# A change to a kernel

A Trainium2 kernel in Tile for eight cores. Each change is traced through the code before it is run; then its result is given, and at the end why.

## The inputs

From the reference program:

~~~python
D_MODEL = 1024
BATCH = 1
SEQ = 1024
DEPTH = 1
SSM_GROUP = 16
SSM_WIDTH = D_MODEL // 2
SSM_GROUPS = SSM_WIDTH // SSM_GROUP
SSM_STATE = 64
CONV_WIDTH = D_MODEL
CONV_K = 3
D_FF = 4 * D_MODEL
NORM_EPS = 1e-6
DT_MIN = 1e-3
DT_MAX = 1e-1
SPLIT_SIZES = (SSM_WIDTH, CONV_WIDTH, CONV_WIDTH, CONV_WIDTH, D_MODEL, D_MODEL)
IN_COLS = sum(SPLIT_SIZES)
SPLIT_POINTS = tuple(int(v) for v in np.cumsum(SPLIT_SIZES)[:-1])
kernel_name = "hybrid_s5_shortconv_gated_block"
~~~

The reference program's inputs, by name, type and shape, before any split over the cores:

~~~text
x: bfloat16 [1, 1024, 1024]
norm_mix_g: bfloat16 [1, 1024]
w_in: bfloat16 [1, 1024, 5632]
b_in: bfloat16 [1, 5632]
lam_re: bfloat16 [1, 32, 64]
lam_im: bfloat16 [1, 32, 64]
log_dt: bfloat16 [1, 32]
ssm_b_re: bfloat16 [1, 32, 64, 16]
ssm_b_im: bfloat16 [1, 32, 64, 16]
ssm_c_re: bfloat16 [1, 32, 16, 64]
ssm_c_im: bfloat16 [1, 32, 16, 64]
ssm_d: bfloat16 [1, 512]
w_glu_a: bfloat16 [1, 512, 1024]
w_glu_b: bfloat16 [1, 512, 1024]
conv_w: bfloat16 [1, 3, 1024]
conv_b: bfloat16 [1, 1024]
w_conv_out: bfloat16 [1, 1024, 1024]
w_out: bfloat16 [1, 1024, 1024]
norm_mlp_g: bfloat16 [1, 1024]
w_ff1: bfloat16 [1, 1024, 4096]
w_ff2: bfloat16 [1, 4096, 1024]
norm_final_g: bfloat16 [1024]
~~~

## The kernel

This version passes the check below. Lines that stand in the diff are not repeated here, as marked.

~~~python
import contextlib
import concourse.bass as bass
import concourse.tile as tile
from concourse import mybir
from concourse.libnrt import (
    PhysicalAddress,
    get_dma_mask_from_physical,
    logical_to_physical_core_id,
)
from concourse.masks import make_identity
BF = mybir.dt.bfloat16
F32 = mybir.dt.float32
AF = mybir.ActivationFunctionType
OP = mybir.AluOpType
POOL = mybir.EngineType.Pool
EPS = 1e-6
# ... lines 17 to 24 stand in the diff
    return {
        "lam_re": (None, every, None),
        "lam_im": (None, every, None),
        "log_dt": (None, every),
        "ssm_b_re": (None, every, None, None),
        "ssm_b_im": (None, every, None, None),
        "ssm_c_re": (None, every, None, None),
        "ssm_c_im": (None, every, None, None),
        "ssm_d": (None, every),
        "conv_w": (None, None, every),
        "conv_b": (None, every),
        "w_ff1": (None, None, "hbm"),
        "w_ff2": (None, "hbm", None),
    }
def _peer(arm, rank):
    lg = arm.logical - arm.logical % 8 + rank
    phys = logical_to_physical_core_id(lg, arm.node_id_4, trn_type="TRN2")
    pa = PhysicalAddress.from_phys(phys)
    return pa, get_dma_mask_from_physical(arm.pa.phys, phys)
def kernel(tc: tile.TileContext, ins: dict, outs: list) -> None:
    nc = tc.nc
# ... lines 46 to 52 stand in the diff
        contextlib.ExitStack() as early_stack,
    ):
        early = early_stack.enter_context(tc.tile_pool(name="early", bufs=1))
        def T(name, shape, dt=BF):
            return (sb if name in KEEP else early).tile(shape, dt, name=name)
# ... lines 58 to 126 stand in the diff
        w_o = T("w_o", [128, 8, 1024])
        w_f1 = T("w_f1", [128, 8, 2048])
        for dst, name in ((w_gb, "w_glu_b"), (w_ga, "w_glu_a")):
            src = ins[name][0].rearrange("(r g a) d -> g r a d", r=8, g=4)
            for gi in range(4):
                sy.dma_start(out=dst[:, gi, :], in_=src[gi])
        for dst, name, n in ((w_co, "w_conv_out", 8), (w_o, "w_out", 8)):
            src = ins[name][0].rearrange("(k p) d -> p k d", p=128)
            for k in range(n):
                sy.dma_start(out=dst[:, k, :], in_=src[:, k, :])
        src = ins["w_ff1"][0].rearrange("(k p) f -> p k f", p=128)
        for q in range(2):
            for k in range(8):
                sy.dma_start(out=w_f1[:, k, 1024 * q : 1024 * q + 1024], in_=src[:, k, 1024 * q : 1024 * q + 1024])
        z_mine = T("z_mine", [128, 4, 128])
        z_all = T("z_all", [128, 4, 128])
        c_mine = T("c_mine", [128, 8, 128])
        c_all = T("c_all", [128, 8, 128])
        g_mine = T("g_mine", [128, 2, 8, 128])
        g_all = T("g_all", [128, 8, 2, 128])
        V0, V1, V2, V3, V4, V5, V6, V7, NK = 0, 9, 18, 26, 34, 42, 50, 51, 52
        kv = T("kv", [128, NK], F32)
        ph = T("ph", [128, NK], F32)
        cidx = T("cidx", [128, 128], F32)
        iota = lambda o, pat, base: g.iota(o, pattern=pat, base=base, channel_multiplier=0, allow_small_or_imprecise_dtypes=True)
        iota(kv[:, 0:18].rearrange("p (a b) -> p a b", a=2), [[0, 2], [1, 9]], 0)
        iota(kv[:, 18:34].rearrange("p (a b) -> p a b", a=2), [[0, 2], [1, 8]], 1)
        iota(kv[:, 34:50].rearrange("p (a b) -> p a b", a=2), [[0, 2], [-1, 8]], 7)
        v.memset(kv[:, 50:52], 1.0)
        iota(cidx[:], [[1, 128]], 0)
        phases = [(0.25, 0.5), (0.5, 0.75), (0.5, 0.25), (0.75, 0.5), (0.25, 0.0), (0.5, 0.25), (0.25, 0.25), (0.0, 0.0)]
        edges = [V0, V1, V2, V3, V4, V5, V6, V7, NK]
        for i, (a, b) in enumerate(phases):
            v.memset(ph[0:64, edges[i] : edges[i + 1]], a)
            v.memset(ph[64:128, edges[i] : edges[i + 1]], b)
        W2PI = 6.28317
        ph2 = T("ph2", [128, 2], F32)
        rb = T("rb", [128, 2], F32)
        v.memset(ph2[:, 0:1], 0.25)
        v.memset(ph2[0:64, 1:2], 0.0)
        v.memset(ph2[64:128, 1:2], 0.5)
        v.tensor_scalar(out=rb[:], in0=ph2[:], scalar1=W2PI, scalar2=None, op0=OP.mult)
        zwin = T("zwin", [128, 4, 240])
        g.memset(zwin[:], 0.0)
        vbuf = T("vbuf", [128, 10, 128])
# ... lines 172 to 202 stand in the diff
                    te.transpose(pt[:, j, :], x_nat[:, t0 + j, 128 * k : 128 * k + 128], ident[:])
                if k % 2 == 0:
                    s.activation(xT[:, k, t0 : t0 + 4, :], pt[:], AF.Copy, scale=g_mix(k))
                else:
                    v.tensor_scalar(out=xT[:, k, t0 : t0 + 4, :], in0=pt[:], scalar1=g_mix(k), scalar2=None, op0=OP.mult)
        fl = lambda t: t[:].rearrange("p a b c -> p (a b c)")
        fl3 = lambda t: t.rearrange("p a b -> p (a b)")
        dt_t = T("dt_t", [128, 4], F32)
        lrdt = T("lrdt", [128, 4], F32)
        theta = T("theta", [128, 4], F32)
        turns = T("turns", [128, 4], F32)
        f1 = T("f1", [128, 4], F32)
        f8 = T("f8", [128, 4], F32)
        f8r = T("f8r", [128, 4], F32)
        cyc = T("cyc", [128, 4, NK], F32)
        cyr = T("cyr", [128, 4, NK], F32)
        ex = T("ex", [128, 4, NK], F32)
        pwr = T("pwr", [128, 4, NK], F32)
        rho = T("rho", [128, 4], F32)
        base = T("base", [128, 4, 128], F32)
        rot = T("rot", [128, 2, 4, 128], F32)
        decay = T("decay", [128, 4, 128], F32)
        wn = T("wn", [128, 4, 8, 16])
        ca = T("ca", [128, 4, 9, 16])
        cas = T("cas", [128, 4, 8, 16])
        def ssm_angles():
            s.activation(dt_t[:], ldt[:], AF.Exp)
            v.tensor_tensor(out=theta[:], in0=lam_im, in1=dt_t[:], op=OP.mult)
            v.tensor_tensor(out=lrdt[:], in0=lam_re, in1=dt_t[:], op=OP.mult)
            v.tensor_scalar(out=turns[:], in0=theta[:], scalar1=1.0 / TWO_PI, scalar2=MAGIC, op0=OP.mult, op1=OP.add)
            v.tensor_scalar(out=turns[:], in0=turns[:], scalar1=-MAGIC, scalar2=None, op0=OP.add)
            C1, C2 = 6.28125, 0.0019350051879882812
            C3 = TWO_PI - C1 - C2
            red = theta
            for c in (C1, C2, C3):
                v.scalar_tensor_tensor(out=red[:], in0=turns[:], scalar=-c, in1=red[:], op0=OP.mult, op1=OP.add)
            v.tensor_scalar(out=f1[:], in0=red[:], scalar1=1.0 / TWO_PI, scalar2=-0.5, op0=OP.mult, op1=OP.max)
            v.tensor_scalar(out=f1[:], in0=f1[:], scalar1=0.5, scalar2=8.0, op0=OP.min, op1=OP.mult)
            v.tensor_scalar(out=f8r[:], in0=f1[:], scalar1=MAGIC, scalar2=None, op0=OP.add)
            v.tensor_scalar(out=f8r[:], in0=f8r[:], scalar1=-MAGIC, scalar2=None, op0=OP.add)
            v.tensor_sub(f8[:], f1[:], f8r[:])
            v.tensor_scalar(out=f1[:], in0=f1[:], scalar1=0.125, scalar2=None, op0=OP.mult)
            bc = lambda t: t[:].unsqueeze(2).to_broadcast([128, 4, NK])
            kb = lambda t: t[:].unsqueeze(1).to_broadcast([128, 4, NK])
            v.tensor_tensor(out=cyc[:], in0=bc(f1), in1=kb(kv), op=OP.mult)
            v.tensor_tensor(out=ex[:], in0=bc(lrdt), in1=kb(kv), op=OP.mult)
            v.tensor_tensor(out=cyc[:], in0=cyc[:], in1=kb(ph), op=OP.add)
            v.tensor_scalar(out=cyr[:], in0=cyc[:], scalar1=MAGIC, scalar2=None, op0=OP.add)
            v.scalar_tensor_tensor(out=cyc[:], in0=cyr[:], scalar=-MAGIC, in1=cyc[:], op0=OP.add, op1=OP.subtract)
            s.activation(ex[:], ex[:], AF.Exp)
            s.activation(rho[:], lrdt[:], AF.Exp, scale=8.0)
            fb = f8[:].unsqueeze(2).to_broadcast([128, 4, 128])
            cb = cidx[:].unsqueeze(1).to_broadcast([128, 4, 128])
            g.tensor_tensor(out=base[:], in0=fb, in1=cb, op=OP.mult)
            s.activation(cyc[:], cyc[:], AF.Sin, scale=-6.2831845)
            v.tensor_tensor(out=pwr[:], in0=cyc[:], in1=ex[:], op=OP.mult)
            for i in range(2):
                e = v if i == 0 else v
                e.tensor_scalar(out=rot[:, i], in0=base[:], scalar1=ph2[:, i : i + 1], scalar2=MAGIC, op0=OP.add, op1=OP.add)
                e.scalar_tensor_tensor(out=rot[:, i], in0=rot[:, i], scalar=-MAGIC, in1=base[:], op0=OP.add, op1=OP.subtract)
                s.activation(rot[:, i], rot[:, i], AF.Sin, scale=-W2PI, bias=rb[:, i : i + 1])
            g.tensor_copy(decay[:], rho[:].unsqueeze(2).to_broadcast([128, 4, 128]))
            g.memset(decay[:, :, 0:1], 0.0)
        def ssm_matrices():
            er = T("er", [128, 4, 2], F32)
            q = T("q", [128, 4, 2], F32)
            q2 = T("q2", [128, 4, 2], F32)
            den = T("den", [128, 4], F32)
            dn2 = T("dn2", [128, 4], F32)
            v.tensor_tensor(out=den[:], in0=lam_re, in1=lam_re, op=OP.mult)
            v.tensor_tensor(out=dn2[:], in0=lam_im, in1=lam_im, op=OP.mult)
            v.tensor_tensor(out=den[:], in0=den[:], in1=dn2[:], op=OP.add)
            v.reciprocal(den[:], den[:])
            v.tensor_scalar(out=pwr[:, :, V6 : V6 + 1], in0=pwr[:, :, V6 : V6 + 1], scalar1=-1.0, scalar2=None, op0=OP.add)
            v.tensor_tensor(out=er[:], in0=pwr[:, :, V6 : V6 + 2], in1=den[:].unsqueeze(2).to_broadcast([128, 4, 2]), op=OP.mult)
            v.tensor_tensor(out=q[:], in0=er[:], in1=lam_re.unsqueeze(2).to_broadcast([128, 4, 2]), op=OP.mult)
            v.tensor_tensor(out=q2[:], in0=er[:], in1=lam_im.unsqueeze(2).to_broadcast([128, 4, 2]), op=OP.mult)
            v.tensor_tensor(out=q[:, :, 0], in0=q[:, :, 0], in1=q2[:, :, 1], op=OP.add)
            v.tensor_tensor(out=q[:, :, 1], in0=q[:, :, 1], in1=q2[:, :, 0], op=OP.subtract)
            bb = T("bb", [128, 2, 4, 16], F32)
            bt = T("bt", [128, 2, 4, 16], F32)
            qb = lambda i: q[:, :, i].unsqueeze(1).unsqueeze(3).to_broadcast([128, 2, 4, 16])
            v.tensor_tensor(out=bb[:], in0=ynat[:], in1=qb(0), op=OP.mult)
            v.tensor_tensor(out=bt[:], in0=ynat[:], in1=qb(1), op=OP.mult)
            v.tensor_tensor(out=bb[:, 0], in0=bb[:, 0], in1=bt[:, 1], op=OP.subtract)
# ... lines 288 to 309 stand in the diff
                te.matmul(ps[:], w_in[:, k, col : col + 128], xT[:, k, 4 * half : 4 * half + 4, :], start=k == 0, stop=k == 7)
            return ps
# ... lines 312 to 338 stand in the diff
                for k in range(8):
                    te.matmul(psu[:, t, :], xT[:, k, t, :], w_in[:, k, 0:64], start=k == 0, stop=k == 7)
            u_nat = T("u_nat", [128, 4, 8, 16])
            v.tensor_tensor(
                out=u_nat[:],
                in0=psu[:].rearrange("p t (g a) -> p g t a", g=4),
                in1=b_u[:].rearrange("p (g a) -> p g a", g=4).unsqueeze(2).to_broadcast([128, 4, 8, 16]),
                op=OP.add,
            )
            ptu = PS("tp", [128, 4, 128], BF, 2)
            for gi in range(4):
                te.transpose(ptu[:, gi, :], u_nat[:, gi].rearrange("p t a -> p (t a)"), ident[:])
            uT = T("uT", [128, 4, 128])
            v.tensor_copy(uT[:], ptu[:])
            wT = T("wT", [128, 4, 128])
            wTs = T("wTs", [128, 4, 128])
            ptw = PS("tp", [128, 4, 128], BF, 2)
            for gi in range(4):
                te.transpose(ptw[:, gi, :], wn[:, gi].rearrange("p t a -> p (t a)"), ident[:])
            v.tensor_copy(wT[:], ptw[:])
            v.tensor_copy(wTs[:, :, 0:64], ptw[:, :, 64:128])
            v.tensor_copy(wTs[:, :, 64:128], ptw[:, :, 0:64])
            dl = T("dl", [128, 4, 128])
            psd = PS("mm", [128, 4, 128], F32, 6)
            for gi in range(4):
                for t in range(8):
                    te.matmul(
                        psd[:, gi, 16 * t : 128],
                        zwin[:, gi, 112 - 16 * t : 240 - 16 * t],
                        ca[:, gi, 0 : 8 - t, :].rearrange("p k a -> p (k a)"),
                        start=t == 0,
                        stop=t == 7,
                    )
            for gi in range(4):
                v.scalar_tensor_tensor(out=dl[:, gi, :], in0=ident[:], scalar=dcol[:, gi : gi + 1], in1=psd[:, gi, :], op0=OP.mult, op1=OP.add)
            psw = PS("mm", [128, 4, 128], F32, 6)
            psx = PS("mm", [128, 4, 128], F32, 6)
            for gi in range(4):
                te.matmul(psw[:, gi, :], wT[:, gi, :], uT[:, gi, :], start=True, stop=True)
            for gi in range(4):
                te.matmul(psx[:, gi, :], wTs[:, gi, :], uT[:, gi, :], start=True, stop=True)
            f3 = lambda t: t.rearrange("p a b -> p (a b)")
            v1 = T("v1", [128, 4, 128], F32)
            v2 = T("v2", [128, 4, 128], F32)
            st = T("st", [128, 4, 128], F32)
            v.tensor_tensor(out=f3(v1[:]), in0=f3(psw[:]), in1=f3(rot[:, 0]), op=OP.mult)
            v.tensor_tensor(out=f3(v2[:]), in0=f3(psx[:]), in1=f3(rot[:, 1]), op=OP.mult)
            v.tensor_tensor(out=f3(v1[:]), in0=f3(v1[:]), in1=f3(v2[:]), op=OP.add)
            v.tensor_tensor_scan(out=f3(st[:]), data0=f3(decay[:]), data1=f3(v1[:]), initial=0.0, op0=OP.mult, op1=OP.add)
            p1 = T("p1", [128, 4, 128])
            p2 = T("p2", [128, 4, 128])
            v.tensor_tensor(out=f3(p1[:]), in0=f3(st[:]), in1=f3(rot[:, 0]), op=OP.mult)
            v.tensor_tensor(out=f3(p2[:]), in0=f3(st[:]), in1=f3(rot[:, 1]), op=OP.mult)
            psy = PS("mm", [128, 4, 128], F32, 6)
            for gi in range(4):
                te.matmul(psy[:, gi, :], dl[:, gi, :], uT[:, gi, :], start=True, stop=False)
                te.matmul(psy[:, gi, 1:128], ca[:, gi, 1:9, :].rearrange("p k a -> p (k a)"), p1[:, gi, 0:127], start=False, stop=False)
                te.matmul(psy[:, gi, 1:128], cas[:, gi].rearrange("p k a -> p (k a)"), p2[:, gi, 0:127], start=False, stop=True)
            s.activation(f3(z_mine[:]), f3(psy[:]), AF.Gelu_apprx_tanh)
            inc = cc.remote_dma_broadcast_einops(z_all[:], z_mine[:], remote_sem=s_z, rearrange="R (S a) g c -> S (R a) g c")
            cc.wait_inc(s_z, inc, acquire=[z_all[:]])
            conv_in(0)
            conv_in(1)
# ... lines 402 to 410 stand in the diff
            gates(1)
            inc = cc.remote_dma_broadcast_einops(g_all[:], g_mine[:], remote_sem=s_g, rearrange="R p i S c -> S p R i c")
            cc.wait_inc(s_g, inc, acquire=[g_all[:]])
            xg = T("xg", [128, 8, 128])
            for b in range(2):
                pt = PS("tp", [128, 4, 128], BF, 2)
                for j in range(4):
                    k = 4 * b + j
                    te.transpose(pt[:, j, :], x_own[:, 0, 128 * k : 128 * k + 128], ident[:])
                for j in range(4):
                    k = 4 * b + j
                    v.tensor_scalar(out=xg[:, k, :], in0=pt[:, j, :], scalar1=g_mlp(k), scalar2=None, op0=OP.mult)
        early_stack.close()
        early = early_stack.enter_context(tc.tile_pool(name="late", bufs=1, reuse_waits="tile"))
        w_f2 = T("w_f2", [128, 16, 1024])
        src = ins["w_ff2"][0].rearrange("(k p) d -> p k d", p=128)
        for k in range(16):
# ... lines 428 to 444 stand in the diff
            for b in range(2):
                psa = PS("mm", [128, 4, 128], F32, 6)
                psb = PS("mm", [128, 4, 128], F32, 6)
                for ps, w in ((psb, w_gb), (psa, w_ga)):
                    for j in range(4):
                        c0 = 512 * b + 128 * j
                        for k in range(4):
                            te.matmul(ps[:, j, :], w[:, k, c0 : c0 + 128], z_all[:, k, :], start=k == 0, stop=k == 3)
                sg = T("sg%d" % b, [128, 4, 128])
                s.activation(f3(sg[:]), f3(psb[:]), AF.Sigmoid)
                a = slice(4 * b, 4 * b + 4)
                v.tensor_tensor(out=sg[:], in0=sg[:], in1=gall[:, a, :], op=OP.mult)
                v.tensor_tensor(out=ya[:, a, :], in0=sg[:], in1=psa[:], op=OP.mult)
            for b in range(2):
                psc = PS("mm", [128, 4, 128], F32, 6)
                for j in range(4):
                    c0 = 512 * b + 128 * j
                    for k in range(8):
                        te.matmul(psc[:, j, :], w_co[:, k, c0 : c0 + 128], c_all[:, k, :], start=k == 0, stop=k == 7)
                a = slice(4 * b, 4 * b + 4)
                yb = T("yb%d" % b, [128, 4, 128], F32)
# ... lines 466 to 477 stand in the diff
                s.activation(mo[:, 4 * b : 4 * b + 4, :], pso[:], AF.Copy)
            for arm in tc.SwitchCoreId([POOL], n=256):
# ... lines 480 to 545 stand in the diff
~~~

## The check

Each version is built for the chip and then run in the instruction-level simulator with its race detector on. The run must end, and the outputs must be finite and agree with the reference within bounds. A version can fail by a data race, a semaphore race, a deadlock, NaN or inf, wrong values, a read of memory that it has not written, or a refusal by the build. The simulator fills memory that was never written with NaN and refuses most reads of bytes that still belong to an earlier tile. Tile gives a tile its slot at its first write; tiles of one tag take their slots in the order in which the code first writes them, while other ready work may be reordered; a deadlock over slots is found when the kernel is built.

## Change 1, to the kernel above

~~~diff
--- before.py
+++ after.py
@@ -17,8 +17,8 @@
 MAGIC = 12582912.0
 TWO_PI = 6.283185307179586
 KEEP = {
-    "x_own", "cols", "g_fin", "w_ga", "w_gb", "w_co", "w_o", "w_f1", "z_mine", "z_all",
-    "c_mine", "c_all", "g_mine", "g_all", "xg", "ident", "pw_exp",
+    "x_own", "cols", "g_fin", "w_ga", "w_gb", "w_co", "w_o", "w_f1", "x_tl", "pairs", "z_mine", "z_all",
+    "c_mine", "c_all", "g_mine", "g_all", "xg", "ident", "sqrt_eps",
 }
 def input_shard_spec():
     every = ("core_a", "core_b", "hbm")
@@ -46,7 +46,7 @@
     out = outs[0]
     v, s, g, te, sy = nc.vector, nc.scalar, nc.gpsimd, nc.tensor, nc.sync
     pid = sy.partition_id()
-    pid_a = s.partition_id()
+    pid_g = g.partition_id()
     with (
         tc.tile_pool(name="sb", bufs=1) as sb,
         tc.tile_pool(name="ps", bufs=1, space=bass.MemoryType.PSUM) as pp,
@@ -58,69 +58,69 @@
         ident = T("ident", [128, 128])
         make_identity(nc, ident[:])
         pw_exp = T("pw_exp", [128, 4], F32)
+        warm = T("warm", [128, 512])
+        v.memset(warm[:], 0.0)
         v.memset(pw_exp[:], -0.5)
+        psw_ = pp.tile([128, 512], F32, name="mm", tag="mm", bufs=6)
+        for i in range(13):
+            te.matmul(psw_[:], warm[:, 0:128], warm[:], start=True, stop=True)
+        s.activation(warm[:, 0:1], warm[:, 0:1], AF.Exp)
+        pairs = T("pairs", [128, 128], F32)
+        for n in range(2):
+            v.tensor_tensor(out=pairs[:, 64 * n : 64 * n + 64], in0=ident[:, 0:64], in1=ident[:, 64:128], op=OP.add)
+        sqrt_eps = T("sqrt_eps", [128, 1], F32)
+        v.memset(sqrt_eps[:], EPS)
         x_nat = T("x_nat", [128, 8, 1024])
         w_in = T("w_in", [128, 8, 704])
-        NR = 37
-        rows = T("rows", [NR, 128])
+        rows = T("rows", [16, 128])
+        rowt = T("rowt", [21, 128])
         ldt = T("ldt", [128, 4])
         cnat = T("cnat", [64, 2, 2, 64])
         ynat = T("ynat", [128, 2, 4, 16])
         b_u = T("b_u", [128, 64])
         x_own = T("x_own", [128, 1, 1024])
-        g_fin = T("g_fin", [128, 1024])
+        g_fin = T("g_fin", [128, 512])
         xsrc = ins["x"][0].rearrange("(c t) d -> c t d", t=8)
         wsrc = ins["w_in"][0].rearrange("(k p) f -> p k f", p=128)
-        def load_x(t):
-            sy.dma_start(out=x_nat[:, t, :], in_=xsrc[:, t, :])
+        def load_x(t, n=1):
+            sy.dma_start(out=x_nat[:, t : t + n, :], in_=xsrc[:, t : t + n, :])
         load_x(0)
         for i, nm in enumerate(("lam_re", "lam_im")):
             s.dma_start(
-                out=rows[25 + 4 * i : 29 + 4 * i, :].rearrange("g (h n) -> g h n", h=2),
+                out=rows[8 + 4 * i : 12 + 4 * i, :].rearrange("g (h n) -> g h n", h=2),
                 in_=ins[nm][0].unsqueeze(1).to_broadcast([4, 2, 64]),
             )
         s.dma_start(out=ldt[:], in_=ins["log_dt"][0].partition_broadcast(128))
         load_x(1)
+        load_x(2, 2)
         s.dma_start(out=rows[0:8, :], in_=ins["norm_mix_g"][0].rearrange("(k p) -> k p", p=128))
-        load_x(2)
-        sy.dma_start(out=rows[8:16, :], in_=ins["norm_mlp_g"][0].rearrange("(k p) -> k p", p=128))
-        sy.dma_start(
-            out=rows[16:19, :],
-            in_=ins["b_in"][0, 512:3584].rearrange("(i r p) -> i r p", i=3, p=128)[:, bass.ds(pid, 1), :],
-        )
-        load_x(3)
-        sy.dma_start(
-            out=rows[19:21, :],
-            in_=ins["b_in"][0, 3584:5632].rearrange("(r i p) -> i r p", i=2, p=128)[:, bass.ds(pid, 1), :],
-        )
-        sy.dma_start(out=rows[21:24, :], in_=ins["conv_w"][0])
-        sy.dma_start(out=rows[24:25, :], in_=ins["conv_b"][:, :])
-        sy.dma_start(
-            out=rows[33:37, :].rearrange("g (t a) -> g t a", t=8),
-            in_=ins["ssm_d"][0].rearrange("(g a) -> g a", a=16).unsqueeze(1).to_broadcast([4, 8, 16]),
-        )
         sy.dma_start(out=w_in[:, :, 448:704], in_=wsrc[:, :, bass.ds(pid * 256 + 3584, 256)])
-        load_x(4)
-        for i, (cn, bn) in enumerate((("ssm_c_re", "ssm_b_re"), ("ssm_c_im", "ssm_b_im"))):
+        load_x(4, 2)
+        load_x(6, 2)
+        sy.dma_start(out=w_in[:, :, 0:64], in_=wsrc[:, :, bass.ds(pid * 64, 64)])
+        for i, bn in enumerate(("ssm_b_re", "ssm_b_im")):
             for h in range(2):
                 sy.dma_start(out=ynat[64 * h : 64 * h + 64, i, :, :], in_=ins[bn][0].rearrange("g n c -> n g c"))
-        load_x(5)
-        for i, (cn, bn) in enumerate((("ssm_c_re", "ssm_b_re"), ("ssm_c_im", "ssm_b_im"))):
+        for i, cn in enumerate(("ssm_c_re", "ssm_c_im")):
             sy.dma_start(
                 out=cnat[:, i, :, :],
                 in_=ins[cn][0].rearrange("g c n -> (g c) n").unsqueeze(1).to_broadcast([64, 2, 64]),
             )
-        load_x(6)
         sy.dma_start(out=b_u[:], in_=ins["b_in"][0, bass.ds(pid * 64, 64)].partition_broadcast(128))
-        load_x(7)
-        sy.dma_start(out=w_in[:, :, 0:64], in_=wsrc[:, :, bass.ds(pid * 64, 64)])
         for i, base in ((1, 1536), (2, 2560), (0, 512)):
             sy.dma_start(
                 out=w_in[:, :, 64 + 128 * i : 192 + 128 * i],
                 in_=wsrc[:, :, bass.ds(pid * 128 + base, 128)],
             )
         sy.dma_start(out=x_own[:], in_=xsrc[:, bass.ds(pid, 1), :])
-        sy.dma_start(out=g_fin[:], in_=ins["norm_final_g"][:].partition_broadcast(128))
+        x_tl = T("x_tl", [128, 2, 512])
+        for n in range(2):
+            a = slice(512 * n, 512 * n + 512)
+            sy.dma_start(
+                out=x_tl[64 * n : 64 * n + 64, :, :],
+                in_=xsrc[:, bass.ds(pid, 1), a].rearrange("(h q) o d -> q h (o d)", h=2),
+            )
+            sy.dma_start(out=g_fin[64 * n : 64 * n + 64, :], in_=ins["norm_final_g"][a].partition_broadcast(64))
         w_ga = T("w_ga", [128, 4, 1024])
         w_gb = T("w_gb", [128, 4, 1024])
         w_co = T("w_co", [128, 8, 1024])
@@ -172,31 +172,58 @@
         v.memset(vbuf[:, 0:2, 0:1], 0.0)
         def PS(tag, shape, dt, bufs):
             return pp.tile(shape, dt, name=tag, tag=tag, bufs=bufs)
-        cols = T("cols", [128, NR], F32)
-        psr = PS("tp", [128, NR], BF, 2)
-        te.transpose(psr[:], rows[:], ident[0:NR, 0:NR])
+        cols = T("cols", [128, 16], F32)
+        colt = T("colt", [128, 21], F32)
+        psr = PS("tp", [128, 16], BF, 2)
+        te.transpose(psr[:], rows[:], ident[0:16, 0:16])
         v.tensor_copy(cols[:], psr[:])
         g_mix = lambda k: cols[:, k : k + 1]
-        g_mlp = lambda k: cols[:, 8 + k : 9 + k]
-        lam_re, lam_im, dcol = cols[:, 25:29], cols[:, 29:33], cols[:, 33:37]
+        lam_re, lam_im = cols[:, 8:12], cols[:, 12:16]
+        g_mlp = lambda k: colt[:, k : k + 1]
+        tcol = lambda i: colt[:, i : i + 1]
+        dcol = colt[:, 17:21]
+        def tail_params():
+            q = g
+            q.dma_start(
+                out=rowt[11:13, :],
+                in_=ins["b_in"][0, 3584:5632].rearrange("(r i p) -> i r p", i=2, p=128)[:, bass.ds(pid_g, 1), :],
+            )
+            q.dma_start(
+                out=rowt[8:11, :],
+                in_=ins["b_in"][0, 512:3584].rearrange("(i r p) -> i r p", i=3, p=128)[:, bass.ds(pid_g, 1), :],
+            )
+            q.dma_start(
+                out=rowt[17:21, :].rearrange("g (t a) -> g t a", t=8),
+                in_=ins["ssm_d"][0].rearrange("(g a) -> g a", a=16).unsqueeze(1).to_broadcast([4, 8, 16]),
+            )
+            q.dma_start(out=rowt[0:8, :], in_=ins["norm_mlp_g"][0].rearrange("(k p) -> k p", p=128))
+            q.dma_start(out=rowt[13:16, :], in_=ins["conv_w"][0])
+            q.dma_start(out=rowt[16:17, :], in_=ins["conv_b"][:, :])
+            pst = PS("tp", [128, 21], BF, 2)
+            te.transpose(pst[:], rowt[:], ident[0:21, 0:21])
+            v.tensor_copy(colt[:], pst[:])
         xT = T("xT", [128, 8, 8, 128])
         sq = T("sq", [128, 1024])
         sq2 = T("sq2", [128, 1024])
         ssq = T("ssq", [128, 8], F32)
         rstd = T("rstd", [128, 8], F32)
-        def normalise(half):
+        def squares(half):
             t0 = 4 * half
             for t in range(t0, t0 + 4):
                 if t % 2 == 0:
                     s.activation(sq[:], x_nat[:, t, :], AF.Square, accum_out=ssq[:, t : t + 1])
                 else:
                     v.scalar_tensor_tensor(out=sq2[:], in0=x_nat[:, t, :], scalar=1.0, in1=x_nat[:, t, :], op0=OP.mult, op1=OP.mult, accum_out=ssq[:, t : t + 1])
+        def scale(half):
+            t0 = 4 * half
             for p in range(2):
                 a = slice(t0 + 2 * p, t0 + 2 * p + 2)
                 g.tensor_scalar(out=rstd[:, a], in0=ssq[:, a], scalar1=1.0 / 1024, scalar2=EPS, op0=OP.mult, op1=OP.add)
                 g.tensor_tensor(out=rstd[:, a], in0=rstd[:, a], in1=pw_exp[:, 0:2], op=OP.pow)
                 for t in range(t0 + 2 * p, t0 + 2 * p + 2):
                     v.tensor_scalar(out=x_nat[:, t, :], in0=x_nat[:, t, :], scalar1=rstd[:, t : t + 1], scalar2=None, op0=OP.mult)
+        def flip(half):
+            t0 = 4 * half
             for k in range(8):
                 pt = PS("tp", [128, 4, 128], BF, 2)
                 for j in range(4):
@@ -288,22 +315,22 @@
             v.tensor_tensor(out=bb[:, 1], in0=bb[:, 1], in1=bt[:, 0], op=OP.add)
             g.tensor_copy(zwin[0:64, :, 112:128], bb[0:64, 0])
             g.tensor_copy(zwin[64:128, :, 112:128], bb[64:128, 1])
-            def cmul(e, out_t, n, x1, x2, v1, v2, name):
-                t1 = T(name + "1", [128, 4, n, 16], F32)
-                t2 = T(name + "2", [128, 4, n, 16], F32)
+            def cmul(e, out_t, n, x1, x2, v1, v2, name, tag):
+                t1 = early.tile([128, 4, n, 16], F32, name=name + "1", tag=tag + "1", bufs=1)
+                t2 = early.tile([128, 4, n, 16], F32, name=name + "2", tag=tag + "2", bufs=1)
                 for tt, xx, vi in ((t1, x1, v1), (t2, x2, v2)):
                     a = xx.unsqueeze(2).to_broadcast([128, 4, n, 16])
                     b = pwr[:, :, vi : vi + n].unsqueeze(3).to_broadcast([128, 4, n, 16])
                     e.tensor_tensor(out=tt[:], in0=a, in1=b, op=OP.mult)
                 e.tensor_tensor(out=fl(out_t), in0=fl(t1), in1=fl(t2), op=OP.add)
-            cmul(v, wn, 8, bb[:, 0], bb[:, 1], V4, V5, "wn")
+            cmul(v, wn, 8, bb[:, 0], bb[:, 1], V4, V5, "wn", "wn")
             xc = T("xc", [128, 2, 4, 16], F32)
             for i in range(2):
                 pc = PS("tp", [128, 64], BF, 2)
                 te.transpose(pc[:], cnat[:, i].rearrange("p h n -> p (h n)"), ident[0:64, 0:64])
                 v.tensor_copy(xc[:, i].rearrange("p g c -> p (g c)"), pc[:])
-            cmul(g, ca, 9, xc[:, 0], xc[:, 1], V0, V1, "ca")
-            cmul(g, cas, 8, xc[:, 0], xc[:, 1], V2, V3, "cs")
+            cmul(g, ca, 9, xc[:, 0], xc[:, 1], V0, V1, "ca", "ca")
+            cmul(g, cas, 8, xc[:, 0], xc[:, 1], V2, V3, "cs", "ca")
         def project(half, col):
             ps = PS("mm", [128, 512], F32, 6)
             for k in range(8):
@@ -312,27 +339,32 @@
         def gates(half):
             for i in range(2):
                 ps = project(half, 448 + 128 * i)
-                s.activation(g_mine[:, i, 4 * half : 4 * half + 4, :], ps[:].rearrange("p (t c) -> p t c", t=4), AF.Sigmoid, bias=cols[:, 19 + i : 20 + i])
+                s.activation(g_mine[:, i, 4 * half : 4 * half + 4, :], ps[:].rearrange("p (t c) -> p t c", t=4), AF.Sigmoid, bias=tcol(11 + i))
         cg = T("cg", [128, 8, 128])
         cb_ = T("cbg", [128, 8, 128])
         def conv_in(half):
             a = slice(4 * half, 4 * half + 4)
             ps = project(half, 64 + 128)
-            s.activation(cg[:, a, :], ps[:].rearrange("p (t c) -> p t c", t=4), AF.Identity, bias=cols[:, 17:18])
+            s.activation(cg[:, a, :], ps[:].rearrange("p (t c) -> p t c", t=4), AF.Identity, bias=tcol(9))
             ps = project(half, 64 + 256)
-            v.scalar_tensor_tensor(out=vbuf[:, 2 + 4 * half : 6 + 4 * half, :], in0=ps[:].rearrange("p (t c) -> p t c", t=4), scalar=cols[:, 18:19], in1=cg[:, a, :], op0=OP.add, op1=OP.mult)
+            v.scalar_tensor_tensor(out=vbuf[:, 2 + 4 * half : 6 + 4 * half, :], in0=ps[:].rearrange("p (t c) -> p t c", t=4), scalar=tcol(10), in1=cg[:, a, :], op0=OP.add, op1=OP.mult)
             ps = project(half, 64)
-            s.activation(cb_[:, a, :], ps[:].rearrange("p (t c) -> p t c", t=4), AF.Identity, bias=cols[:, 16:17])
+            s.activation(cb_[:, a, :], ps[:].rearrange("p (t c) -> p t c", t=4), AF.Identity, bias=tcol(8))
         with tc.collective(
             replica_groups=[list(range(8))],
             shared_outs=[z_all[:], c_all[:], g_all[:]],
             sems=3,
         ) as cc:
             s_z, s_c, s_g = cc.sems
-            normalise(0)
+            squares(0)
+            scale(0)
+            flip(0)
+            squares(1)
+            scale(1)
             ssm_angles()
-            normalise(1)
+            tail_params()
             gates(0)
+            flip(1)
             ssm_matrices()
             psu = PS("mm", [128, 8, 64], F32, 6)
             for t in range(8):
@@ -402,9 +434,9 @@
             v.tensor_copy(vbuf[:, 0:2, 1:128], vbuf[:, 8:10, 0:127])
             o1 = T("o1", [128, 8, 128], F32)
             o2 = T("o2", [128, 8, 128], F32)
-            v.tensor_scalar(out=o1[:], in0=vbuf[:, 0:8, :], scalar1=cols[:, 21:22], scalar2=cols[:, 24:25], op0=OP.mult, op1=OP.add)
-            v.scalar_tensor_tensor(out=o2[:], in0=vbuf[:, 1:9, :], scalar=cols[:, 22:23], in1=o1[:], op0=OP.mult, op1=OP.add)
-            v.scalar_tensor_tensor(out=o1[:], in0=vbuf[:, 2:10, :], scalar=cols[:, 23:24], in1=o2[:], op0=OP.mult, op1=OP.add)
+            v.tensor_scalar(out=o1[:], in0=vbuf[:, 0:8, :], scalar1=tcol(13), scalar2=tcol(16), op0=OP.mult, op1=OP.add)
+            v.scalar_tensor_tensor(out=o2[:], in0=vbuf[:, 1:9, :], scalar=tcol(14), in1=o1[:], op0=OP.mult, op1=OP.add)
+            v.scalar_tensor_tensor(out=o1[:], in0=vbuf[:, 2:10, :], scalar=tcol(15), in1=o2[:], op0=OP.mult, op1=OP.add)
             v.tensor_tensor(out=c_mine[:], in0=o1[:], in1=cb_[:], op=OP.mult)
             inc = cc.remote_dma_broadcast_einops(c_all[:], c_mine[:], remote_sem=s_c, rearrange="R p S c -> S p R c")
             cc.wait_inc(s_c, inc, acquire=[c_all[:]])
@@ -428,17 +460,16 @@
             sy.dma_start(out=w_f2[:, k, :], in_=src[:, k, :])
         hg = T("hg", [128, 8, 128])
         hg_p = T("hg_p", [128, 8, 128])
-        part = T("part", [128, 1024])
-        part_p = T("part_p", [128, 1024])
-        o_fin = T("o_fin", [128, 1024])
-        rank0 = T("rank0", [128, 8, 1024])
-        g.memset(rank0[:], 0.0)
+        part = T("part", [128, 2, 512])
+        part_p = T("part_p", [128, 2, 512])
+        o_fin = T("o_fin", [128, 2, 512])
+        rank0 = T("rank0", [128, 2, 8, 512])
         with tc.collective(
             replica_groups=[list(range(8))],
             shared_outs=[hg_p[:], part_p[:], rank0[:]],
-            sems=3,
+            sems=4,
         ) as cc:
-            s_h, s_p, s_f = cc.sems
+            s_h, s_p, s_f0, s_f1 = cc.sems
             m_t = T("m_t", [128, 8, 128])
             ya = T("ya", [128, 8, 128], F32)
             gall = g_all[:].rearrange("p r i c -> p (r i) c")
@@ -466,12 +497,15 @@
                 v.tensor_tensor(out=yb[:], in0=psc[:], in1=gall[:, 8 + 4 * b : 12 + 4 * b, :], op=OP.mult)
                 v.tensor_tensor(out=m_t[:, a, :], in0=yb[:], in1=ya[:, a, :], op=OP.add)
             mo = T("mo", [128, 8, 128])
-            for b in range(2):
-                pso = PS("mm", [128, 4, 128], F32, 6)
-                for j in range(4):
-                    c0 = 512 * b + 128 * j
-                    for k in range(8):
-                        te.matmul(pso[:, j, :], w_o[:, k, c0 : c0 + 128], m_t[:, k, :], start=k == 0, stop=k == 7)
+            psos = [PS("mm", [128, 4, 128], F32, 6) for _ in range(2)]
+            for kh in range(2):
+                for b in range(2):
+                    for j in range(4):
+                        c0 = 512 * b + 128 * j
+                        for k in range(4 * kh, 4 * kh + 4):
+                            te.matmul(psos[b][:, j, :], w_o[:, k, c0 : c0 + 128], m_t[:, k, :], start=k == 0 and j == 0, stop=k == 7)
+            for b in range(2):
+                pso = psos[b]
                 for j in range(4):
                     k = 4 * b + j
                     v.scalar_tensor_tensor(out=hg[:, k, :], in0=pso[:, j, :], scalar=g_mlp(k), in1=xg[:, k, :], op0=OP.mult, op1=OP.add)
@@ -480,66 +514,80 @@
                 pa, mask = _peer(arm, (arm.logical % 8) ^ 1)
                 cc.remote_dma(hg_p[:], hg[:], remote_sem=s_h, pid=pa.pnc, routing_id=pa.rid, dma_engine_mask=mask)
                 cc.wait_inc(s_h, mask.bit_count(), acquire=[hg_p[:]])
-            h = T("h", [128, 1024], F32)
-            sq = T("sqh", [128, 1024])
-            pth = PS("tp", [128, 8, 128], BF, 2)
-            for k in range(8):
-                te.transpose(pth[:, k, :], mo[:, k, :], ident[:])
-            v.tensor_tensor(out=h[:], in0=f3(pth[:]), in1=x_own[:, 0, :], op=OP.add)
-            ssq_h = T("ssq_h", [128, 1], F32)
-            inv_h = T("inv_h", [128, 1], F32)
-            s.activation(sq[:], h[:], AF.Square, accum_out=ssq_h[:])
-            v.tensor_scalar(out=inv_h[:], in0=ssq_h[:], scalar1=1.0 / 1024, scalar2=EPS, op0=OP.mult, op1=OP.add)
+            h = T("h", [128, 2, 512], F32)
+            sq = T("sqh", [128, 512])
+            pth = PS("tp", [128, 2, 4, 128], BF, 2)
+            for b in range(2):
+                for n in range(2):
+                    for j in range(4):
+                        te.transpose(pth[64 * n : 64 * n + 64, b, j, :], mo[:, 4 * n + j, 64 * b : 64 * b + 64], ident[:])
+            v.tensor_tensor(out=f3(h[:]), in0=pth[:].rearrange("p a b c -> p (a b c)"), in1=f3(x_tl[:]), op=OP.add)
+            ssq_h = T("ssq_h", [128, 2], F32)
+            inv_h = T("inv_h", [128, 2], F32)
+            for b in range(2):
+                s.activation(sq[:], h[:, b], AF.Square, accum_out=ssq_h[:, b : b + 1])
+            psh = PS("tp", [128, 2], F32, 2)
+            te.matmul(psh[:], pairs[:], ssq_h[:], start=True, stop=True)
+            v.tensor_scalar(out=inv_h[:], in0=psh[:], scalar1=1.0 / 1024, scalar2=EPS, op0=OP.mult, op1=OP.add)
             v.reciprocal(inv_h[:], inv_h[:])
             f_own = T("f_own", [128, 16, 128])
             f_par = T("f_par", [128, 16, 128])
             for src_t, dst_t, nm in ((hg, f_own, "a"), (hg_p, f_par, "b")):
                 for b in range(4):
                     psf = PS("mm", [128, 4, 128], F32, 6)
-                    for j in range(4):
-                        c0 = 512 * b + 128 * j
-                        for k in range(8):
-                            te.matmul(psf[:, j, :], w_f1[:, k, c0 : c0 + 128], src_t[:, k, :], start=k == 0, stop=k == 7)
+                    for kh in range(2):
+                        for j in range(4):
+                            c0 = 512 * b + 128 * j
+                            for k in range(4 * kh, 4 * kh + 4):
+                                te.matmul(psf[:, j, :], w_f1[:, k, c0 : c0 + 128], src_t[:, k, :], start=k == 0 and j == 0, stop=k == 7)
                     a = slice(4 * b, 4 * b + 4)
                     r = early.tile([128, 4, 128], BF, name="relu", tag="relu", bufs=2)
                     s.activation(r[:], psf[:], AF.Relu)
                     v.tensor_tensor(out=dst_t[:, a, :], in0=r[:], in1=r[:], op=OP.mult)
-            def ff2(f_t):
-                pair = []
-                for n in range(2):
-                    ps = PS("mm", [128, 512], F32, 6)
-                    for k in range(16):
-                        te.matmul(ps[:], f_t[:, k, :], w_f2[:, k, 512 * n : 512 * n + 512], start=k == 0, stop=k == 15)
-                    pair.append(ps)
-                return pair
-            pq = ff2(f_par)
-            s.activation(part[:, 0:512], pq[0][:], AF.Copy)
-            s.activation(part[:, 512:1024], pq[1][:], AF.Copy)
+            def ff2(f_t, b):
+                ps = PS("mm", [128, 512], F32, 6)
+                for k in range(16):
+                    for n in range(2):
+                        te.matmul(
+                            ps[64 * n : 64 * n + 64, :],
+                            f_t[:, k, 64 * b : 64 * b + 64],
+                            w_f2[:, k, 512 * n : 512 * n + 512],
+                            start=k == 0,
+                            stop=k == 15,
+                        )
+                return ps
+            for b in range(2):
+                ps = ff2(f_par, b)
+                s.activation(part[:, b, :], ps[:], AF.Copy)
             for arm in tc.SwitchCoreId([POOL], n=256):
                 pa, mask = _peer(arm, (arm.logical % 8) ^ 1)
                 cc.remote_dma(part_p[:], part[:], remote_sem=s_p, pid=pa.pnc, routing_id=pa.rid, dma_engine_mask=mask)
                 cc.wait_inc(s_p, mask.bit_count(), acquire=[part_p[:]])
-            pq = ff2(f_own)
-            v.scalar_tensor_tensor(out=h[:], in0=part_p[:], scalar=inv_h[:], in1=h[:], op0=OP.mult, op1=OP.add)
             ssf = T("ssf", [128, 2], F32)
-            for n in range(2):
-                a = slice(512 * n, 512 * n + 512)
-                v.scalar_tensor_tensor(out=h[:, a], in0=pq[n][:], scalar=inv_h[:], in1=h[:, a], op0=OP.mult, op1=OP.add)
-                s.activation(sq[:, a], h[:, a], AF.Square, accum_out=ssf[:, n : n + 1])
-            rf = T("rf", [128, 1], F32)
-            v.tensor_tensor(out=rf[:], in0=ssf[:, 0:1], in1=ssf[:, 1:2], op=OP.add)
-            g.tensor_scalar(out=rf[:], in0=rf[:], scalar1=1.0 / 1024, scalar2=EPS, op0=OP.mult, op1=OP.add)
-            g.tensor_tensor(out=rf[:], in0=rf[:], in1=pw_exp[:, 0:1], op=OP.pow)
-            v.scalar_tensor_tensor(out=o_fin[:], in0=h[:], scalar=rf[:], in1=g_fin[:], op0=OP.mult, op1=OP.mult)
-            for arm in tc.SwitchCoreId([POOL], n=256):
-                me = arm.logical % 8
-                pa, mask = _peer(arm, 0)
-                cc.remote_dma(rank0[:, me, :], o_fin[:], remote_sem=s_f, pid=pa.pnc, routing_id=pa.rid, dma_engine_mask=mask)
-                if me == 0:
-                    total = 0
-                    for r in range(8):
-                        p = logical_to_physical_core_id(arm.logical + r, arm.node_id_4, trn_type="TRN2")
-                        total += get_dma_mask_from_physical(p, arm.pa.phys).bit_count()
-                    cc.wait_inc(s_f, total, acquire=[rank0[:]])
-        osrc = out[0].rearrange("(c t) d -> c t d", t=8)
-        sy.dma_start(out=osrc, in_=rank0[:])
+            rf = T("rf", [128, 2], F32)
+            for b, s_f in ((0, s_f0), (1, s_f1)):
+                ps = ff2(f_own, b)
+                c = slice(b, b + 1)
+                v.scalar_tensor_tensor(out=h[:, b], in0=part_p[:, b], scalar=inv_h[:, c], in1=h[:, b], op0=OP.mult, op1=OP.add)
+                v.scalar_tensor_tensor(out=h[:, b], in0=ps[:], scalar=inv_h[:, c], in1=h[:, b], op0=OP.mult, op1=OP.add)
+                s.activation(sq[:], h[:, b], AF.Square, accum_out=ssf[:, c])
+                psn = PS("tp", [128, 1], F32, 2)
+                te.matmul(psn[:], pairs[:], ssf[:, c], start=True, stop=True)
+                s.activation(rf[:, c], psn[:], AF.Sqrt, scale=1.0 / 1024, bias=sqrt_eps[:])
+                v.reciprocal(rf[:, c], rf[:, c])
+                v.scalar_tensor_tensor(out=o_fin[:, b], in0=h[:, b], scalar=rf[:, c], in1=g_fin[:], op0=OP.mult, op1=OP.mult)
+                for arm in tc.SwitchCoreId([POOL], n=256):
+                    me = arm.logical % 8
+                    pa, mask = _peer(arm, 0)
+                    cc.remote_dma(rank0[:, b, me, :], o_fin[:, b, :], remote_sem=s_f, pid=pa.pnc, routing_id=pa.rid, dma_engine_mask=mask)
+                    if me == 0:
+                        total = 0
+                        for r in range(8):
+                            p = logical_to_physical_core_id(arm.logical + r, arm.node_id_4, trn_type="TRN2")
+                            total += get_dma_mask_from_physical(p, arm.pa.phys).bit_count()
+                        cc.wait_inc(s_f, total, acquire=[rank0[:, b]])
+        osrc = out[0].rearrange("(b q r) (n d) -> b n q r d", b=2, q=64, n=2)
+        with tc.If(pid == 0):
+            for b in range(2):
+                for n in range(2):
+                    sy.dma_start(out=osrc[b, n], in_=rank0[64 * n : 64 * n + 64, b])
~~~

### Trace

1. Hunks in order.
   - KEEP gains `x_tl`, `pairs` and `sqrt_eps`, and loses `pw_exp`. `pid_a` becomes `pid_g`.
   - Setup: `warm`, 13 dummy matmuls into an "mm" bank, `pairs`, `sqrt_eps`; `rows` shrinks to 16 and `rowt` has 21 rows; `g_fin` becomes [128,512]; x loads are merged; `x_tl` is new.
   - Columns: `cols` (16) and `colt` (21). `tail_params` loads `rowt` from the Pool queue. `normalise` is split into `squares`, `scale` and `flip`.
   - `cmul` scratch: the "ca" tags are shared. Gate, conv and tap scalars move to `tcol`.
   - Late part: split tiles, no `rank0` memset, four semaphores.
   - `psos` and `psf` start flags; `pth` in halves; `psh`; `ff2` by token half; Sqrt finish; two sends; output under `tc.If`.

2. Dummy matmuls. `warm` is memset before being read. All 13 use start=True, and nothing reads `psw_`. The Exp on `warm[:, 0:1]` writes a column that the matmuls read, and Tile tracks that WAR. This closes at `v.memset(warm[:], 0.0)`.

3. `pairs`: column 64n+m receives ident[p,m]+ident[p,64+m], which is 1 exactly when p mod 64 = m. As lhsT it adds partitions q and q+64 and gives the sum to both. The operands are F32, and the output is 2 columns or 1 in PSUM. Correct.

4. Are the parameter rows all written?
   - `rows`: 0:8 mix gain, 8:12 lam_re, 12:16 lam_im, total 16.
   - `rowt`: 0:8, 8:11, 11:13, 13:16, 16:17, 17:21, total 21.
   - `tcol(8)`, `tcol(9)`, `tcol(10)` are the old columns 16, 17, 18; `tcol(11+i)` is the old 19+i; `tcol(13..15)` are the taps; `tcol(16)` is the conv bias; `colt[:, 17:21]` is `dcol`.
   - `tail_params()` stands before `gates(0)`, and `pid_g` belongs to the queue that uses it.

   Closed for the early half. Where `colt` lives is taken up in step 10.

5. `scale(1)` before `flip(1)`: `x_nat[4:8]` is scaled, then transposed. `gates(0)` needs only xT tokens 0..3, which `flip(0)` wrote. `cas` scratch of 8 reuses the 9-wide slots with bufs=1; the first pair's last reader is the `ca` add, which precedes the new write in code. No cycle.

6. `start=k == 0 and j == 0`. Each `psos[b]` is 4×128×4 = 2048 bytes, one bank.
   - At kh=0, j=0, k=0 the bank's bits clear.
   - j=1, k=0 finds its columns clear and overwrites; k=1 adds. j=3, k=3 ends the half.
   - kh=1, j=0, k=4 finds bits set and adds.

   The Trainium skill's PSUM page gives this idiom: first flag only on the first matmul of the bank, disjoint columns. `psf` is alike. The old per-j start was safe because each j ended before the next began. Closed.

7. `ff2` interleaves n=0 on partitions 0:64 with n=1 on 64:128 of one bank, each with start at k=0. The second start clears quadrants 2 and 3 only, by the same page's zero region rule. Both have K=128, so no separate row tiles arise. Correct.

8. Layout of the tail.
   - `pth[64n+q, b, j, c]` is mo[c, 4n+j, 64b+q], that is token chunk 64b+q and feature 512n+128j+c.
   - `x_tl[64n+q, h, :]` comes from chunk 64h+q, features 512n onward. These agree.
   - `pth` is 2·4·128·2 = 2048 bytes, one "tp" bank; 6+2 banks stay at eight.
   - `g_fin` halves match n.
   - The output view has row 512b+8q+r, and `rank0[64n+q, b, r]` matches it.

9. Final sends. `s_f0` and `s_f1` are separate, each with its own total on rank 0. Core 0 waits for b=0 before sending b=1; its peers need nothing from that. Is the removed memset needed? Only cores other than 0 read unfilled `rank0`, and `with tc.If(pid == 0):` now skips that read. On core 0 all eight slots of each b are filled before `wait_inc` acquires them. How other cores' outputs are judged is not printed.

10. Pool lifetime of each new name. `T` chooses `sb if name in KEEP else early`. `x_tl`, `pairs`, `sqrt_eps`, `g_fin` and `cols` are in KEEP. `pw_exp` left KEEP, and its late use (`OP.pow` on `rf`) is gone. `colt = T("colt", [128, 21], F32)` is not in KEEP, so it goes to the early pool. Is `colt` read after `early_stack.close()`? Its uses in `gates`, `conv_in`, the taps, `dcol` and `xg` come before. But `g_mlp = lambda k: colt[:, k : k + 1]` is used again in

    `v.scalar_tensor_tensor(out=hg[:, k, :], in0=pso[:, j, :], scalar=g_mlp(k), in1=xg[:, k, :], ...)`

    This stands inside the second collective, after the close and after the "late" pool opens with `reuse_waits="tile"`. The previous `g_mlp` read `cols`, which is kept. The suspicion does not close.

11. What follows from the late read. A tile's release depends on all its accessors, so `colt` is not released until the eight `hg` operations have run. Late tiles take the early pool's space and wait for the release of the tiles they overlap. `hg` itself, `m_t`, `ya`, `sg`, `yb` and `mo` are late tiles, and `m_t` must be written before `pso`, which must precede the `hg` reads of `colt`. If a late slot that lies over `colt` is needed on that path, its wait is on an operation that it feeds: late write → `pso` → `hg` read of `colt` → `colt` release → late slot. That is a cycle over slots.

12. Does `colt` lie in reused bytes? Before it the early pool has about 16 KiB of `x_nat`, 11 KiB of `w_in` and several KiB of small tiles. Late tiles begin with 32 KiB of `w_f2`, and come to more than 80 KiB with `rank0` at 16 KiB. An offset near 34 KiB is inside the reused span. Which late tile covers it depends on the allocator and is not settled here. If the release were instead placed at the close, the same line would read gains from bytes that a late tile owns: a stale read.

13. Correction to the reach of step 11: a slot over `colt` that belongs only to `w_f2` would merely delay its loads, since `w_f2` feeds `ff2`, after `hg`. The cycle is therefore not proved for every layout, but the use after the close is certain.

14. Weighing. Accumulation flags, half layouts, semaphores and parameter rows hold. The one certain fault is `colt` missing from KEEP while `g_mlp` is used after `early_stack.close()`. By the release rule the likeliest first symptom is a slot cycle found at build; a refused read of another tile's bytes is next, then a builder check on a released tile. Forecast: failure, by deadlock over slots.

Verdict before the run: it deadlocks (chance of passing: 6 in 100).

### Result

The version deadlocked.

~~~text
concourse.bass_interp.DeadlockException: Deadlock detected!
Core 0, ins I-786, BassTilePoolBoundary (release boundary of pool early) from kernel.py::455 deadlocked waiting for instruction I-1033, InstTensorScalarPtr from kernel.py::511 to complete in instruction I-786
Core 0, ins I-786, BassTilePoolBoundary (release boundary of pool early) from kernel.py::455 deadlocked waiting for instruction I-1035, InstTensorScalarPtr from kernel.py::511 to complete in instruction I-786
Core 0, ins I-786, BassTileP
~~~

## Trying a fix

Step 10 found it. The boundary I-786 at line 455 is `early_stack.close()`; I-1033 and I-1035 at line 511 are `hg` operations reading `colt` through `g_mlp(k)`. The message is cut after its second entry. `colt` must live in `sb`, as `cols` does.

~~~diff
--- before.py
+++ after.py
@@ -19,5 +19,5 @@
 KEEP = {
     "x_own", "cols", "g_fin", "w_ga", "w_gb", "w_co", "w_o", "w_f1", "x_tl", "pairs", "z_mine", "z_all",
-    "c_mine", "c_all", "g_mine", "g_all", "xg", "ident", "sqrt_eps",
+    "c_mine", "c_all", "g_mine", "g_all", "xg", "ident", "sqrt_eps", "colt",
 }
 def input_shard_spec():
~~~

With `colt` in `sb`, the early boundary no longer waits for the `hg` operations. Every other name read after the close is in KEEP or is a late tile. The cost is 21 F32 values, 84 bytes per partition before padding. The first fault stopped the build, so the unproved parts are the `rank0` sends without a memset, the half-partition matmuls and the output under `tc.If`. The traced layouts and counts agree, so a pass is likely. Chance of passing: 82 in 100.

The patched version stopped with an error in the simulator.

~~~text
concourse.bass_interp.WorkerFailure: Worker process crashed during simulation: 1 (exit code 1), 3 (exit code 1), 4 (exit code 1), 5 (exit code 1), 6 (exit code 1), 7 (exit code 1), 8 (exit code 1)
Worker 1 raised RuntimeError: I-1004: start=False matmul into mm_966 outside an open accumulation group in that PSUM bank (none started, already stopped, or the data belongs to another group): missing start=True?
(The other workers' errors are in this exception's `raised`, and on stderr.)
~~~

### A second try, on top of the first

The first fault is gone: the build passed its boundary. A fault that it hid now shows, inside the loops that step 6 closed. Worker 1 refuses I-1004, a `start=False` matmul into `mm_966`, likely `psos[0]`; the other workers' errors are not printed. If 966 and 967 name the two tiles and the matmuls start at 968, I-1004 has index 36. Half 0 takes indices 0 to 31; indices 32 to 35 are kh=1, b=0, j=0, k=4 to 7. Index 35 carries `stop=k == 7`, so index 36, j=1, k=4, follows the close. The change made one start serve four j but left four stops. The bank needs its only stop on its last matmul, k=7 and j=3. The `psf` loop has the same slip.

~~~diff
--- before.py
+++ after.py
@@ -504,5 +504,5 @@
                         c0 = 512 * b + 128 * j
                         for k in range(4 * kh, 4 * kh + 4):
-                            te.matmul(psos[b][:, j, :], w_o[:, k, c0 : c0 + 128], m_t[:, k, :], start=k == 0 and j == 0, stop=k == 7)
+                            te.matmul(psos[b][:, j, :], w_o[:, k, c0 : c0 + 128], m_t[:, k, :], start=k == 0 and j == 0, stop=k == 7 and j == 3)
             for b in range(2):
                 pso = psos[b]
@@ -540,5 +540,5 @@
                             c0 = 512 * b + 128 * j
                             for k in range(4 * kh, 4 * kh + 4):
-                                te.matmul(psf[:, j, :], w_f1[:, k, c0 : c0 + 128], src_t[:, k, :], start=k == 0 and j == 0, stop=k == 7)
+                                te.matmul(psf[:, j, :], w_f1[:, k, c0 : c0 + 128], src_t[:, k, :], start=k == 0 and j == 0, stop=k == 7 and j == 3)
                     a = slice(4 * b, 4 * b + 4)
                     r = early.tile([128, 4, 128], BF, name="relu", tag="relu", bufs=2)
~~~

Each bank now has one start and one stop, first and last in its order, so every `start=False` matmul falls in an open group. The sums do not change. The `psd` chains already end with a narrow stop and are read whole. The main risk is `ff2`, whose two partition halves start and stop in turn in one bank: a check by whole bank would refuse it, one by quadrant would not. The `rank0` sends and the `tc.If` output are also unproved. Chance of passing: 77 in 100.

The patched version passed the check.

The run confirms both kept-tile and stop edits together for the check; the patched version was not run on a chip. The `colt` edit cures the deadlock without added order and gives up nothing of the change beyond 84 bytes per partition in `sb`. The stop edits cure only the checker's objection, since the sums stay the same. The `psf` stop was never tested alone, and the numbering behind "index 36" rests on an assumed start at 968.

## Why change 1 failed

Two rules decide the case. A pool's release waits for all accessors of its tiles, so a tile whose read after the close depends on tiles of a later pool over the same bytes has to live in a pool that outlasts it. Before the change `g_mlp` read `cols`, which stands in `KEEP`; that protected the late line.

The second rule is the simulator's: in this kernel a matmul with `start=False` has to fall in an open group of its PSUM bank, and a stop on the same partitions closes that group even though other columns still await their second half. Groups on different quadrants of one bank open and close apart, as the passing `ff2` shows. Before the change the `w_o` and `w_f1` loops ran each j from its own start to its own stop before the next j began, so no chain was left half done.

By the Trainium skill's PSUM page, the last-matmul flag has no observable effect on trn2, and the written-bits stay set until the next first flag. The misplaced stops would therefore not change the sums there; moving them cures the fault for the check.

On a chip. The build stops while the instructions are being ordered, so no program exists and nothing reaches a chip.

The trace in hindsight. The forecast was right, and step 10 decided it; step 11 gave the release rule. Step 13 is not borne out where it says a slot over `colt` used only by `w_f2` "would merely delay its loads": the message shows one boundary for the whole pool, "release boundary of pool early", so the address of `colt` was likely not the point. The result settles the doubts of steps 12 and 13: the failure is a cycle at the boundary, not a stale read. The message prints only that the boundary waits for the `hg` operations; that these wait in turn for the boundary through late tiles such as `m_t` is inferred.

Step 6 followed the start flags and the written-bits rightly but closed without looking at the stops. The run after the first try refused exactly such a bank, and step 14's "one certain fault" left this second one out. Its sentence that the accumulation flags hold is false for the check, because of the stops. The patched version keeps the start flags and moves the stops. The passing run also bears out step 7 for the check: the two halves of `ff2` share a bank with a start and a stop each.

Step 9 is false where it says that core 0 waits for b=0 before sending b=1: `cc.wait_inc` only declares the count and holds no engine, so core 0's later reads and writes of `rank0[:, b]` wait for it, but its send for b=1 does not. This has no part in either fault.

To carry over. When a change moves values from a kept tile to a new one, follow every lambda or alias over it past the close of its pool, and check that the new name is in the list that decides the pool. A read after the close makes the pool's release wait on work that may itself come after the release. When a change merges several accumulation chains under one start, move the stop as well: the simulator wants it on the last matmul of the merged group. Groups on different quadrants of one bank may each keep their own start and stop.
